# A change to a kernel

A Trainium2 kernel in raw Bass. Each change is traced through the code before it is run; then its result is given, and at the end why.

## The inputs

From the reference program:

~~~python
D_MODEL = 1024
BATCH = 1
SEQ = 256
DEPTH = 2
HEAD_DIM = 64
NSA_HEADS = 8
NSA_GROUPS = 2
NSA_HPG = NSA_HEADS // NSA_GROUPS
CMP_LEN = 32
CMP_STRIDE = 16
CMP_HIDDEN = 256
SEL_BLK = 64
N_SEL = 16
WINDOW = 512
DSA_HEADS = 8
DSA_KV_RANK = 128
IDX_HEADS = 8
IDX_DIM = 64
DSA_TOPK = 256
DIFF_HEADS = 8
DIFF_DIM = 64
D_FF = 4 * D_MODEL
NUM_BUCKETS = 32
MAX_DISTANCE = 128
REL_HEADS = NSA_HEADS + DSA_HEADS
QBLK = 128
N_EVEN = (DEPTH + 1) // 2
N_ODD = DEPTH // 2
ALPHA = (2 * DEPTH) ** 0.25
BETA = (8 * DEPTH) ** -0.25
NEG_INF = -1e30
BIG = 1e9
EPS = 1e-5
NSA_Q = NSA_HEADS * HEAD_DIM
NSA_KV = 2 * NSA_GROUPS * HEAD_DIM
NSA_GATE = NSA_HEADS * 3
DSA_Q = DSA_HEADS * HEAD_DIM
EVEN_SIZES = (NSA_Q, NSA_KV, NSA_KV, NSA_KV, NSA_GATE, DSA_Q, DSA_KV_RANK, IDX_HEADS * IDX_DIM, IDX_DIM, IDX_HEADS)
EVEN_IN = sum(EVEN_SIZES)
EVEN_OUT = NSA_Q + DSA_HEADS * HEAD_DIM
ODD_IN = 3 * DIFF_HEADS * 2 * DIFF_DIM
ODD_OUT = DIFF_HEADS * 2 * DIFF_DIM
DEPTH_2 = 1
CONV_W = 5
def setup_inputs(seed=0):
    out = dict(first_inputs(seed))
    for name, value in second_inputs(seed + 1).items():
        if name != "x":
            out[name + "_2"] = value
    return out
def setup_inputs(seed=0):
    import zlib
    import numpy as np
    out = dict(_drawn_inputs(seed))
    spreads = {}
    factors = {'nsa_pe_k': 19.988,
     'dsa_kv_norm': 8.0,
     'diff_subln': 8.0,
     'dn_out_norm_2': 11.687,
     'q_norm_2': 27.356,
     'k_norm_2': 27.284,
     'norm_mix_post_2': 3.6,
     'norm_mlp_pre_2': 13.642,
     'norm_mlp_post_2': 51.804}
    for name, (base, spread) in spreads.items():
        noise = np.random.default_rng([zlib.crc32(name.encode()), seed]).standard_normal(out[name].shape)
        drawn = base * np.exp(spread * noise) if base else spread * noise
        out[name] = __import__('jax').numpy.asarray(drawn.astype(out[name].dtype))
    for name, factor in factors.items():
        out[name] = (out[name] * factor).astype(out[name].dtype)
    return out
~~~

## The kernel

This version passes the check below. Parts that the changes do not touch are left out, as marked.

~~~python
import math
from contextlib import ExitStack
from functools import partial
import numpy as np
import concourse.bass as bass
from concourse import mybir
F32 = mybir.dt.float32
F32R = mybir.dt.float32r
ALU = mybir.AluOpType
ACT = mybir.ActivationFunctionType
AX_X = mybir.AxisListType.X
ROOTS = "natural_log_exp_and_others"
P = 128
D = 1024
KT = D // P
SEQ = 256
QT = SEQ // P
DFF = 4 * D
META = 16
# ... lines 20 to 29 left out
SCALE = 64 ** -0.5
# ... lines 31 to 57 left out
    at = np.where(dist >= 0, t5_bucket(dist), NUM_BUCKETS)
# ... lines 59 to 92 left out
class Signal:
# ... lines 94 to 104 left out
    def up(self, *name):
        self.counts[self.on] += 1
        if name:
            self.also(*name)
        return self.sems[self.on], 1
    def also(self, *name):
        here = (self.sems[self.on], self.counts[self.on])
        assert self.counting or self.told[name][1] == here[1], name
        self.told[name] = here
    def at(self, *name):
        return self.told.get(name, (None, 1)) if self.counting else self.told[name]
# ... lines 116 to 122 left out
    def up(self, name):
        if name not in self.sems:
            self.sems[name] = self.ctx.enter_context(self.nc.semaphore(f"in_{name}"))
        self.counts[name] = self.counts.get(name, 0) + 1
        return self.sems[name], 16
    def at(self, name, times=1):
        return self.sems.get(name), 16 * times
# ... lines 130 to 136 left out
    def take(self, e, name, signal, *told, hold=False):
        i = self.free.pop(0)
        if self.emptied[i] is not None:
            of, what = self.emptied[i]
            e.wait_ge(*of.at(*what))
        self.emptied[i] = (signal, told)
        self.by_name[name] = i
        if not hold:
            self.free.append(i)
        return self.t[i]
# ... lines 147 to 158 left out
        self.at, self.top = 0, 0
    def take(self, name, *shape, rows=P, dtype=F32, at=None):
        n = int(np.prod(shape))
        if at is None:
            at, self.at = self.at, self.at + -(-n // 8) * 8
        assert self.base + 4 * (at + n) <= self.end, (name, at, n, (self.end - self.base) // 4)
        self.top = max(self.top, at + n)
        t = self.nc.alloc_sbuf_tensor_at(name, [P, n], dtype, offset=self.base + 4 * at)
        a = t[0:rows, :]
        if len(shape) == 2:
            return a.rearrange("p (a b) -> p a b", a=shape[0])
        if len(shape) == 3:
            return a.rearrange("p (a b c) -> p a b c", a=shape[0], b=shape[1])
        return a
# ... lines 173 to 213 left out
        at, n = at_n
        w = w[:, at * n:at * n + n, :]
    return np.ascontiguousarray(w).reshape(P, -1)
def program(nc, I, out):
    ctx = ExitStack()
    with ctx:
        mem = Memory(nc)
        pe, act, vec, pool = (Signal(nc, ctx, n) for n in ("tensor", "scalar", "vector", "gpsimd"))
# ... lines 222 to 227 left out
        eps6 = mem.take("eps6", 1)
# ... lines 229 to 260 left out
        bias = mem.take("bias", 16, SEQ)
# ... lines 262 to 320 left out
        after = late_at + (6 + 2 * LEVELS) * P
        a_log_row, dtb_row = mem.take("a_log_row", 8, at=after), mem.take("dtb_row", 8, at=after + 8)
        qk_norm_row = mem.take("qk_norm_row", 2, 64, at=after + 16)
# ... lines 324 to 445 left out
        def rsqrt(e, dst, src, scale, eps, *told):
            n = src.shape[0]
            e.activation(dst, src, ACT.Ln, bias=eps[0:n, 0:1], scale=scale).then_inc(*act.up())
            e.wait_ge(*act.now())
            e.activation(dst, dst, ACT.Exp, scale=-0.5).then_inc(*act.up(*told))
# ... lines 451 to 663 left out
        def pair_copy(e, dst, name, i0, scale=1.0):
# ... lines 665 to 672 left out
        def ev_scalar(e):
# ... lines 674 to 692 left out
            for t in range(QT):
                e.activation(sq[:, t, :], ps.of(("kv", t))[:, 0:P], ACT.Square, accum_out=stats[:, 0, t:t + 1]).then_inc(
# ... lines 695 to 774 left out
        def ev_vector(e):
# ... lines 776 to 778 left out
            e.memset(eps6, 1e-6).then_inc(*vec.up("ones"))
# ... lines 780 to 864 left out
            e.tensor_reduce(cst[:, 0, :], z, AX_X, ALU.max).then_inc(*vec.up())
# ... lines 866 to 868 left out
            e.tensor_tensor(z, z, cst[:, 0, :].unsqueeze(2).broadcast_to([P, QT * 8, NCMP]), ALU.subtract).then_inc(
                *vec.up("pc_max"))
            e.wait_ge(*act.at("pc"))
            e.tensor_reduce(cst[:, 1, :], z, AX_X, ALU.add).then_inc(*vec.up())
# ... lines 873 to 880 left out
            e.tensor_tensor(z, z, cst[:, 3, :].unsqueeze(2).broadcast_to([P, QT * 8, NCMP]), ALU.mult).then_inc(
# ... lines 882 to 892 left out
        def ev_gpsimd(e):
# ... lines 894 to 913 left out
            e.wait_ge(*landed.at("bias", 2))
            e.tensor_copy(bc[:, 0:8, 0:first], bias[:, 0:8, P + CMP_LEN - 1::CMP_STRIDE]).then_inc(*pool.up())
            e.tensor_copy(bc[:, 8:16, :], bias[:, 0:8, CMP_LEN - 1::CMP_STRIDE][:, :, 0:NCMP]).then_inc(*pool.up("bc"))
# ... lines 917 to 1125 left out
        def attention_scalar(e):
            def turn_copy(u):
                unit_turn_scalar(e, u, slot_free(u, pe, "values"))
            for d in range(8):
# ... lines 1130 to 1138 left out
                if d >= 1:
                    if d < 3:
                        e.wait_ge(*pe.at("product", "dq1", d - 1))
                        e.activation(dqT[:, d + 1, :], ps.of(("dq1", d - 1))[:, 0:SEQ], ACT.Copy, scale=SCALE).then_inc(
# ... lines 1143 to 1184 left out
        def attention_vector(e):
# ... lines 1186 to 1202 left out
            def mask_bias(h):
                if h < 8:
                    if h >= 2:
                        e.wait_ge(*vec.at("z", DSA0 + h - 2))
                    e.tensor_tensor(dbias[:, h % 2, 0:P], bias[:, 8 + h, P:SEQ], taken[:, 0:P], ALU.add).then_inc(
# ... lines 1208 to 1269 left out
        def attention_gpsimd(e):
            def mask_bias(h):
                e.tensor_tensor(dbias[:, h % 2, P:UC], bias[:, 8 + h, :], taken[:, P:UC], ALU.add).then_inc(
# ... lines 1273 to 1307 left out
        def feature_high(e, by, tag, t, i, dst, halves_, at, rows=P):
# ... lines 1309 to 1311 left out
        def feature_low(e, tag, t, i, dst, halves_, at, rows=P):
# ... lines 1313 to 1328 left out
        def norm_scalar(e, tag, c0):
            g, b = mod_cols[:, 0, :], mod_cols[:, 1, :]
            for t in range(QT):
# ... lines 1332 to 1338 left out
                e.activation(n_tok[:, t, 512:D], y_tmp[:, t, 512:D], ACT.Identity, scale=rstd, bias=shift).then_inc(
# ... lines 1340 to 1355 left out
        def add_half(e, tag, t, half, x_ready=None):
# ... lines 1357 to 1364 left out
        def residual_half(e, tag, sub, t, half, x_ready=None):
# ... lines 1366 to 1446 left out
        def mlp_scalar(e, tag, base, tmp, beside={}):
            end = len(WEIGHTS)
            round_weights(e, base + 2)
            for step in range(N_UP + LAG):
                if step < N_UP:
# ... lines 1452 to 1458 left out
                    e.activation(r_, r_, ACT.Square).then_inc(*act.up())
# ... lines 1460 to 1566 left out
        def diff_scalar(e):
            def copy_pair(i, part):
# ... lines 1569 to 1574 left out
                e.activation(dst[:, s:s + 2, :], ps.of(("pair", i, part))[:, :].rearrange("p (a b) -> p a b", a=2),
                             ACT.Copy, scale=SCALE if part == 0 else 1.0).then_inc(*act.up("pair", i, part))
# ... lines 1577 to 1626 left out
        def diff_vector(e):
# ... lines 1628 to 1631 left out
            def pair_norm(i):
                e.wait_ge(*act.at("o_root", i))
                e.tensor_tensor(o_tok[:, i % 2].rearrange("p (a b) -> p a b", a=4),
                                ps.of(("o2", i))[:, :].rearrange("p (a b) -> p a b", a=4),
                                o_st[:, i % 2, 1].unsqueeze(2).broadcast_to([P, 4, P]), ALU.mult).then_inc(
# ... lines 1637 to 1646 left out
            e.tensor_reduce(lam_c[:, 0:2], lam_p.rearrange("p (a d) -> p a d", a=2), AX_X, ALU.add).then_inc(
# ... lines 1648 to 1691 left out
        mem.at = after_cols
# ... lines 1693 to 1703 left out
        kv_tok = mem.take("kv_tok", 3, 2, 512)
        z_tok = mem.take("z_tok", QT, 512)
        aqk_at = mem.at
        aqk = mem.take("aqk", 3, 10, 64)
        assert mem.at <= late_at, (mem.at, late_at)
        BUFS = ("a", "qk", "aT", "qk_last", "x", "xT", "w", "bv", "bek", "kdec", "qdec", "s")
        mem.at = two_at
# ... lines 1711 to 1713 left out
        assert mem.at <= two_at + KT * L2 + D + 12 * (L2 + 4)
# ... lines 1715 to 1720 left out
        meta_bufs = [{**{n: mem.take(f"d{d}_{n}_meta", 4, META, at=early_at[d] + 3 * 512 + i * 64)
                         for i, n in enumerate(("a", "aT", "w"))},
                      "x": mem.take(f"d{d}_x_meta", 8, META, at=early_at[d] + 3 * 512 + 3 * 64),
# ... lines 1724 to 1727 left out
        mem.at = phase_base + 4640
        aT = mem.take("aT", 4, SEQ)
        akT = mem.take("akT", 2, L2)
        rot_at = mem.at
# ... lines 1732 to 1739 stand in the diff
        za = [mem.take(f"za{i}", 2, L2, at=aqk_at + i * 2 * L2) for i in range(2)]
        paT = [mem.take(f"paT{i}", 2, UC, at=(rot_at, aqk_at + 4 * L2)[i]) for i in range(2)]
        ast = [mem.take(f"ast{i}", 2, 4, at=rot_at + 2 * UC + 8 * i) for i in range(2)]
        assert 4 * L2 + 2 * UC <= 3 * 10 * 64 and 2 * QT * 4 * 64 <= 2 * UC + 32 + 480
# ... lines 1744 to 1755 stand in the diff
        post_mlp = mem.take("post_mlp", D)
        st3 = mem.take("st3", QT, 16)
        relu_end = mem.take("relu_end", 2, 512)
        post_mix = mem.take("post_mix", D, at=after + 336)
# ... lines 1760 to 1762 left out
        EVERY = slice(0, L2)
        def rows_of(t):
            return slice(TOK_AT[t], TOK_AT[t] + TT_ROWS[t])
        mix_pre = col("mix_pre", 0, KT)
        def meta_tensor(e):
            features_tensor(e, "b2", 2, meta_n, (act, act), META, act)
        def meta_norm_scalar(e):
            e.wait_ge(*landed.at("late", LATE))
            e.activation(meta_n, meta_x, ACT.Square, accum_out=rms[0:META, 0, 2:3]).then_inc(*act.up())
            e.wait_ge(*act.now())
            rsqrt(e, rms[0:META, 1, 2:3], rms[0:META, 0, 2:3], 1.0 / D, eps6)
            e.wait_ge(*act.now())
            e.activation(meta_n, meta_x, ACT.Copy, scale=rms[0:META, 1, 2:3]).then_inc(*act.up("normed", "b2", 2))
# ... lines 1776 to 1785 left out
        def two_norms_scalar(e):
            for t in range(QT):
# ... lines 1788 to 1792 left out
                e.activation(n_tok[:, t, 0:512], x_tok[:, t, 0:512], ACT.Square, accum_out=sums[:, 0:1]).then_inc(*act.up())
                e.wait_ge(*act.now())
                e.activation(stats[:, t, 20:21], sums[:, 0:1], ACT.Identity, bias=eps6, scale=1.0 / D).then_inc(*act.up())
                e.wait_ge(*vec.at("x", "m1", t, 1))
                e.activation(n_tok[:, t, 512:D], x_tok[:, t, 512:D], ACT.Square, accum_out=sums[:, 1:2]).then_inc(*act.up())
# ... lines 1798 to 1811 left out
        def two_norms_vector(e):
# ... lines 1813 to 1827 left out
            def second_norm(t):
                e.wait_ge(*act.at("rms", t))
                e.tensor_scalar(n_tok[:, t, 512:D], x_tok[:, t, 512:D], rms[:, 1, t:t + 1], None, ALU.mult).then_inc(
# ... lines 1831 to 1867 left out
        def rows_tensor(e, kv):
            for t in (2, 0, 1):
# ... lines 1870 to 1874 left out
                m.then_inc(*pe.up("kv_tok", kv, t))
        def rows_scalar(e, kv):
            for t in (2, 0, 1):
                r = TT_ROWS[t]
                e.wait_ge(*pe.at("kv_tok", kv, t))
                e.activation(kv_tok[0:r, t, kv, :], ps.of(("kv_tok", kv, t))[0:r, :], ACT.Copy).then_inc(
                    *act.up("kv_tok", kv, t))
        def in_tensor(e, axial, ahead):
# ... lines 1883 to 1901 left out
            for t in range(3):
                b = ps.take(e, ("akv", t), act, "akv", t)
                m = token_product3(e, weights(IN2 + 6), CW, w_split, slice(TOK_AT[t], TOK_AT[t] + P), b[:, 0:CW])
                m.then_inc(*pe.up("akv", t))
            pe.also("used", IN2 + 6)
# ... lines 1907 to 1909 left out
            steps_of(ahead, 1)
            rows_product(e, IN2 + 8, "aq1")
            steps_of(ahead, 2)
# ... lines 1913 to 1923 stand in the diff
                e.activation(conv[:, i, 0:L2], ps.of(("sums", i))[:, 0:L2], ACT.Ln, bias=eps6[:, 0:1]).then_inc(*act.up("ln", i))
            grp = slice(4 * g4, 4 * g4 + 4)
            e.wait_ge(*act.now())
            e.activation(conv[:, grp, 0:L2], conv[:, grp, 0:L2], ACT.Exp, scale=-0.5).then_inc(*act.up("rsqrt", g4))
        def in_scalar(e, axial, ahead):
# ... lines 1929 to 1933 left out
            def silu(g4):
                grp = slice(4 * g4, 4 * g4 + 4)
# ... lines 1936 to 1946 left out
            for t in range(3):
                r = TT_ROWS[t]
                b = ps.of(("akv", t))
                e.wait_ge(*pe.at("akv", t))
                e.activation(aqk[0:r, t, 8:10, :], b[0:r, 0:P].rearrange("p (h d) -> p h d", d=64), ACT.Copy).then_inc(*act.up())
                e.activation(av[0:r, t, :], b[0:r, P:CW], ACT.Copy).then_inc(*act.up("akv", t))
# ... lines 1953 to 1960 stand in the diff
            e.wait_ge(*vec.at("g_abs"))
            e.activation(st2[:, :, 16:24], st2[:, :, 16:24], ACT.Exp, scale=-1.0).then_inc(*act.up())
            e.wait_ge(*act.now())
            e.activation(st2[:, :, 16:24], st2[:, :, 16:24], ACT.Ln, bias=ones[:, 0:1]).then_inc(*act.up("g_ln"))
            for half in range(2):
                round_weights(e, IN2 + 9 + half)
                e.wait_ge(*pe.at(f"aq{half}"))
                e.activation(aqk[:, 0:2, 4 * half:4 * half + 4, :],
# ... lines 1969 to 1975 stand in the diff
            for half in range(2):
                e.wait_ge(*pe.at(f"z{half}"))
                e.activation(z_tok[:, :, half * CW:(half + 1) * CW], ps.of(f"z{half}")[:, :].rearrange("p (t n) -> p t n", t=2),
                             ACT.Silu).then_inc(*act.up(f"z{half}"))
# ... lines 1980 to 1995 stand in the diff
                tap = lambda i, j: col("conv", j * 12 + i)
# ... lines 1997 to 2018 left out
                c.then_inc(*(vec.up("ba") if t == 2 else vec.up()))
# ... lines 2020 to 2026 stand in the diff
                if g4 == 0:
# ... lines 2028 to 2035 left out
            e.tensor_tensor(g_, g_, dtb_row.unsqueeze(1).broadcast_to([P, 3, 8]), ALU.add).then_inc(*vec.up())
# ... lines 2037 to 2046 left out
            e.wait_ge(*vec.now())
            e.tensor_tensor(g_, g_, ex_row.unsqueeze(1).broadcast_to([P, 3, 8]), ALU.mult).then_inc(*vec.up("bg"))
# ... lines 2049 to 2054 stand in the diff
            sum_queries_vector(e, 1)
            steps_of(ahead, 1)
            lower_weights(e, OUT2)
        def in_gpsimd(e):
# ... lines 2059 to 2061 left out
            turn_tables_gpsimd(e)
            for g4 in (1, 0):
# ... lines 2064 to 2072 stand in the diff
                decay_gpsimd(e, d, d)
            for d in range(2):
# ... lines 2075 to 2077 left out
        def steps_of(axial, n):
            for _ in range(n):
                next(axial)
# ... lines 2081 to 2083 left out
        def wide(a):
            return a.unsqueeze(1).broadcast_to([a.shape[0], 4, a.shape[1]])
        def by_head(b, C, n=None):
            return b[0:C, :].rearrange("p (h c) -> p h c", h=4)[:, :, 0:C if n is None else n]
        def per_head(c):
            return c.unsqueeze(2).broadcast_to([c.shape[0], 4, P])
        def by_half(b, rows, n, at=0, groups=4):
            return b[rows, at:at + groups * HALF].rearrange("p (g c) -> p g c", g=groups)[:, :, 0:n]
        def halves_of(k, B, C, real, back):
            if not real:
                return (slice(0, C),), None, None, B["x"][0:C], B["w"][0:C, :, 0:C]
# ... lines 2095 to 2099 left out
        before = {(0, 0): (0, 2), (0, 1): (0, 0), (1, 1): (1, 2), (1, 0): (1, 1)}
        def delta_tensor(e, d, t, first):
# ... lines 2102 to 2108 left out
            at = lambda h: slice(h * HALF, h * HALF + N)
            g = ba[0:C, t, 8 + 4 * d:12 + 4 * d]
            four = lambda b: [b[0:C, h * P:h * P + C] for h in range(4)]
            b = ps.take(e, ("gc", k), act, "e_tot_in", k)
# ... lines 2113 to 2119 stand in the diff
            e.matmul(b[0:C, 0:4], M1, g, start=True, stop=True)
            e.matmul(b[:, 4:8], ones[0:C, :], g, start=True, stop=True).then_inc(*pe.up("gc", k))
# ... lines 2122 to 2217 left out
        def delta_scalar(e, d, t, first):
# ... lines 2219 to 2226 left out
            def scaled_rows(name, kv, scale, *told):
                for h in range(4):
                    e.activation(B[name][0:C, h, :], kv_tok[0:C, t, kv, tok(h)], ACT.Copy, scale=scale[0:C, h:h + 1]).then_inc(
# ... lines 2230 to 2236 left out
            e.activation(B["w"][0:C, :, 0:n], gc[0:C].unsqueeze(2).broadcast_to([C, 4, n]), ACT.Copy).then_inc(*act.up("w", k))
# ... lines 2238 to 2256 left out
            for l in range(1, n_levels):
                if l == rows_level:
                    if not first:
                        e.wait_ge(*pe.at("s", (d, 2)))
                    e.wait_ge(*vec.at("bg", k))
                    if real:
                        scaled_rows("bv", 1, beta)
                    else:
                        scaled_rows("bv", 1, beta, "rows", k)
                yield
# ... lines 2267 to 2284 left out
        def delta_vector(e, d, t, first):
# ... lines 2286 to 2339 left out
            for l in range(1, n_levels):
# ... lines 2341 to 2344 left out
                else:
                    e.tensor_tensor(ws, by_half(b, slice(0, C), N), level(l, 1 - back, slice(0, C)), ALU.mult).then_inc(*vec.up("w", k, l))
# ... lines 2347 to 2356 left out
                elif l == n_levels - 1:
                    e.tensor_tensor(xs[:, 4:8, :], xs[:, 4:8, :], by_half(b, slice(0, C), N, 4 * HALF), ALU.subtract).then_inc(
                        *vec.up("xT", k, l))
                elif turns(real, l):
                    e.tensor_tensor(xs[:, 0:4, :], xs[:, 0:4, :], by_half(b, slice(0, C), N), ALU.subtract).then_inc(*vec.up("x", k, l))
                    turn_inverse(l)
                else:
                    e.tensor_tensor(xs, xs, by_half(b, slice(0, C), N, 0, 8), ALU.subtract).then_inc(*vec.up("x", k, l))
# ... lines 2365 to 2382 left out
            if real:
# ... lines 2384 to 2386 left out
                vec.also("s", k)
            else:
# ... lines 2389 to 2395 stand in the diff
                    live.append(ahead if k == (0, 0) else chunks(*k, k[1] == 2 or k[0] == k[1]))
                waiting = [c for c in waiting if c[1] > n]
                steps, done, left = (0 if n == 0 else 2 if n < 5 else 1), 0, []
# ... lines 2399 to 2404 stand in the diff
                live = left
                n += 1
            for _ in axial:
                pass
        AXIAL = [(pair, t) for pair in range(4) for t in range(QT)]
        def axial_tensor(e):
            for step in range(len(AXIAL) + 2):
                u = step - 2
                if u >= 0:
                    pair, t = AXIAL[u]
                    g = pair // 2
                    if t == 0:
                        ps.take(e, ("heads2", pair), vec, "o", "axial", 4 + pair, hold=True)
# ... lines 2418 to 2424 left out
                    if t == 1:
                        pe.also("heads2", pair)
# ... lines 2427 to 2429 left out
                if 0 <= u < len(AXIAL):
                    for i in range(2):
# ... lines 2432 to 2436 left out
                        e.transpose(b[0:META, 2 * P:3 * P], z[:, SEQ:L2], ident).then_inc(*pe.up("aturn", u, i))
                    yield
                u = step
                if u < len(AXIAL):
                    pair, t = AXIAL[u]
# ... lines 2442 to 2447 stand in the diff
                                 start=True, stop=True).then_inc(*pe.up("alogits", u, i))
                    yield
        def axial_scalar(e):
            for step in range(len(AXIAL) + 2):
                u = step - 2
                if u >= 0:
                    if u % 2:
                        head_out_scalar(e, 4 + u // 2, ("heads2", u // 2), "axial")
                    yield
                u = step - 1
                if 0 <= u < len(AXIAL):
                    if u >= 2:
                        e.wait_ge(*pe.at("avalues", u - 2))
                    for i in range(2):
# ... lines 2462 to 2464 left out
                        e.activation(p_[0:META, SEQ:UC], b[0:META, SEQ:UC], ACT.Copy).then_inc(
# ... lines 2466 to 2468 left out
                if u < len(AXIAL):
# ... lines 2470 to 2474 left out
                    for i in range(2):
                        h = 2 * pair + i
                        e.activation(z[:, i, :], ps.of(("alogits", u, i))[:, 0:L2], ACT.Exp, bias=st[:, i, 0:1],
                                     scale=q_len(t, h, 1), accum_out=st[:, i, 1:2]).then_inc(*act.up("ae", u, i))
# ... lines 2479 to 2482 left out
        def turn_keys_tensor(e):
            b = ps.take(e, "akT", act, "akT")
            e.wait_ge(*pool.at("rot_k"))
            for t in range(3):
                r = TT_ROWS[t]
                m = e.transpose(b[:, t * P:t * P + r], rot_k[0:r, t].rearrange("p a b -> p (a b)"), ident[0:r, 0:r])
            m.then_inc(*pe.up("akT"))
        def turn_queries_tensor(e, half):
            b = ps.take(e, ("aT", half), act, "aT", half)
            e.wait_ge(*pool.at("rot", half))
            for i in range(2):
                for t in range(QT):
                    m = e.transpose(b[:, i * SEQ + t * P:i * SEQ + (t + 1) * P],
                                    rot[:, t, 2 * i:2 * i + 2, :].rearrange("p a b -> p (a b)"), ident)
            m.then_inc(*pe.up("aT", half))
        def square_queries_scalar(e, half):
# ... lines 2499 to 2501 left out
            e.activation(sqk, aqk[:, 0:2, 4 * half:4 * half + 4, :], ACT.Square).then_inc(*act.up("query_square", half))
        def copy_keys_scalar(e):
            b = ps.of("akT")
            e.wait_ge(*pe.at("akT"))
            for g in range(2):
                for half in range(2):
                    c = e.activation(akT[HALVES[half], g, :], b[HALVES[g], 0:L2], ACT.Copy)
                    c.then_inc(*(act.up("akT") if g and half else act.up()))
        def copy_queries_scalar(e, half):
# ... lines 2511 to 2524 stand in the diff
            e.wait_ge(*pool.now())
            e.wait_ge(*act.at("w", (d, t)))
            e.memset(buf[d, t]["xT"][HALVES[1 - back], :, HALVES[back]], 0.0).then_inc(*pool.up("blank", (d, t)))
        def decay_gpsimd(e, d, t):
            B = buf[d, t]
            e.wait_ge(*pool.now())
# ... lines 2531 to 2539 stand in the diff
                e.tensor_tensor(split(turn_table[:, :, i, :]), split(rope[:, 0:2, 32 * trig:32 * trig + 32]),
                                row[:, :, s, :].unsqueeze(1).broadcast_to([P, 2, 2, 16]), ALU.mult).then_inc(*pool.up())
            pool.also("tables")
# ... lines 2543 to 2563 stand in the diff
            lo_hi = lambda v: [turned(v)[:, :, :, i, :] for i in range(2)]
            trig = lambda t, i: rope[0:TT_ROWS[t], t, 32 * i:32 * i + 32].rearrange("p (a d) -> p a d", a=2).unsqueeze(1).broadcast_to(
                [TT_ROWS[t], 2, 2, 16])
            tmp = lambda t, i: sqk_k[0:TT_ROWS[t], t, :, 32 * i:32 * i + 32].rearrange("p n (a d) -> p n a d", a=2)
            e.wait_ge(*vec.at("key_sum"))
            e.wait_ge(*pool.at("key_scaled"))
            for t in range(3):
                lo_, hi_ = lo_hi(aqk[0:TT_ROWS[t], t, 8:10, :])
                e.tensor_tensor(tmp(t, 0), hi_, trig(t, 1), ALU.mult).then_inc(*pool.up())
                e.tensor_tensor(tmp(t, 1), lo_, trig(t, 1), ALU.mult).then_inc(*pool.up())
            for t in range(3):
                (lo_, hi_), (o_lo, o_hi) = lo_hi(aqk[0:TT_ROWS[t], t, 8:10, :]), lo_hi(rot_k[0:TT_ROWS[t], t])
                e.tensor_tensor(o_lo, lo_, trig(t, 0), ALU.mult).then_inc(*pool.up())
                e.tensor_tensor(o_hi, hi_, trig(t, 0), ALU.mult).then_inc(*pool.up())
            pool.also("key_cos")
# ... lines 2579 to 2583 left out
            pool.also("rot_k")
        def rotate_queries_gpsimd(e, half):
            hs = slice(4 * half, 4 * half + 4)
            turned = lambda v: v.rearrange("p n (a s d) -> p n a s d", a=2, s=2)
# ... lines 2588 to 2593 stand in the diff
            for t in range(QT):
                lo_, hi_ = lo_hi(aqk[:, t, hs, :])
                e.tensor_tensor(tmp(t, 0), hi_, table(t, 1), ALU.mult).then_inc(*pool.up())
                e.tensor_tensor(tmp(t, 1), lo_, table(t, 3), ALU.mult).then_inc(*pool.up())
            if half:
                e.wait_ge(*pe.at("aT", 0))
            for t in range(QT):
                (lo_, hi_), (o_lo, o_hi) = lo_hi(aqk[:, t, hs, :]), lo_hi(rot[:, t])
                e.tensor_tensor(o_lo, lo_, table(t, 0), ALU.mult).then_inc(*pool.up())
                e.tensor_tensor(o_hi, hi_, table(t, 2), ALU.mult).then_inc(*pool.up())
            pool.also("query_cos", half)
            e.wait_ge(*pool.at("query_cos", half))
            for t in range(QT):
                o_lo, o_hi = lo_hi(rot[:, t])
                e.tensor_tensor(o_lo, o_lo, tmp(t, 0), ALU.subtract).then_inc(*pool.up())
                e.tensor_tensor(o_hi, o_hi, tmp(t, 1), ALU.add).then_inc(*pool.up())
            pool.also("rot", half)
        def axial_vector(e):
            for step in range(len(AXIAL) + 2):
                u = step - 2
                if u >= 0:
                    if u % 2:
                        head_out_vector(e, 4 + u // 2, ("heads2", u // 2), "axial")
# ... lines 2617 to 2621 left out
                if u < len(AXIAL):
                    pair, t = AXIAL[u]
                    st = ast[u % 2]
                    for i in range(2):
# ... lines 2626 to 2633 stand in the diff
                        e.wait_ge(*act.at("ae", u, i))
                        e.reciprocal(st[:, i, 2:3], st[:, i, 1:2]).then_inc(*vec.up("arecip", u, i))
# ... lines 2636 to 2638 left out
        def end_tensor(e):
            out_begin(e, "y2")
            for n, i in enumerate((2, 3)):
                e.wait_ge(*vec.at("o", "axial", 2 * i + 1))
                out_step(e, "y2", OUT2 + n, heads_of(i), n == 0)
# ... lines 2644 to 2651 left out
            out_tail(e, "y2", (OUT2 + 2, OUT2 + 3), (heads_of(0), heads_of(1)))
            for t in range(QT):
                for half in range(2):
                    ps.give(("y2", t, half))
            for t in range(QT):
                keep_running(e, IDLE["y2"][t], "y2", t)
                for i in range(2):
                    b = ps.take(e, ("T", "y2", t, i), END_PUTS[t][i], "h_put", "y2", t, i)
                    e.wait_ge(*vec.at("post", "y2", t, i))
                    for k in range(4):
                        m = e.transpose(b[:, tok(k)], x_tok[:, t, (4 * i + k) * P:(4 * i + k + 1) * P], ident)
                    m.then_inc(*pe.up("T", "y2", t, i))
            keep_running(e, IDLE["y2"][QT], "y2", QT)
            mlp_tensor(e, "m2", MLP2, {}, "y2")
        def dn_group(t):
            return slice(None), slice(0, 4), tok(t)
        def post_norm_scalar(e, tag, t, beside=()):
            st = st3[:, t, :]
            for half in range(2):
# ... lines 2671 to 2681 stand in the diff
            else:
                e.activation(st[:, 3:4], st[:, 3:4], ACT.Exp, scale=-0.5, bias=st[:, 10:11]).then_inc(*act.up("post_root", tag, t))
        def mlp_length_scalar(e):
            for t in range(QT):
                st = st3[:, t, :]
                e.wait_ge(*vec.at("post", "y2", t, 1))
                e.activation(n_end[:, t, :], x_tok[:, t, :], ACT.Square, accum_out=st[:, 8:9]).then_inc(*act.up())
                e.wait_ge(*act.now())
                e.activation(st[:, 9:10], st[:, 8:9], ACT.Ln, bias=eps6[:, 0:1], scale=1.0 / D).then_inc(*act.up())
# ... lines 2691 to 2694 left out
                e.activation(st[:, 11:12], st[:, 11:12], ACT.Copy, scale=1.0 / D).then_inc(*act.up("mlp_length", t))
        def end_scalar(e):
            mlp_pre = col("mlp_pre", 0, KT)
            for t in range(QT):
                e.wait_ge(*vec.at("dn_sum", t))
                rsqrt(e, st2[:, t, 4:8], st2[:, t, 0:4], 1.0 / P, eps6, "dn_root", t)
# ... lines 2701 to 2707 left out
            for t in range(QT):
                post_norm_scalar(e, "y2", t, [partial(feature_puts, e, act, "y2", 0, 0, h_end, 0, mlp_pre, None, P)] if t else ())
            feature_high(e, act, "y2", 0, 0, h_end, x_split, 0)
            feature_puts(e, act, "y2", 0, 1, h_end, 0, mlp_pre, None, P)
            feature_high(e, act, "y2", 0, 1, h_end, x_split, 0)
            for i in range(2):
                feature_high(e, vec, "y2", 1, i, h_end, x_split, P)
# ... lines 2715 to 2718 left out
        def post_norm_vector(e, tag, which, t):
            st = st3[:, t, :]
            e.wait_ge(*landed.at("post", which + 1))
            for half in range(2):
                cs = half_cols(half)
# ... lines 2724 to 2731 stand in the diff
                cs = half_cols(half)
                e.wait_ge(*vec.at("gained", tag, t, half))
                e.scalar_tensor_tensor(x_tok[:, t, cs], n_end[:, t, cs], st[:, 3:4], x_tok[:, t, cs], ALU.mult, ALU.add).then_inc(
                    *vec.up("post", tag, t, half))
        def end_vector(e):
            for t in range(QT):
# ... lines 2738 to 2742 left out
                e.tensor_reduce(s0, osq, AX_X, ALU.add).then_inc(*vec.up("dn_sum", t))
                e.wait_ge(*act.at("dn_root", t))
                e.tensor_tensor(o4, o4, s1.unsqueeze(2).broadcast_to([P, 4, P]), ALU.mult).then_inc(*vec.up())
# ... lines 2746 to 2765 left out
        def tensor(e):
# ... lines 2767 to 2778 left out
            pe.stage("two")
# ... lines 2780 to 2786 stand in the diff
            e.preload_act_table_set(ROOTS)
# ... lines 2788 to 2804 left out
            axial, ahead = axial_scalar(e), delta_scalar(e, 0, 0, True)
# ... lines 2806 to 2812 stand in the diff
        def vector(e):
# ... lines 2814 to 2819 left out
            mlp_vector(e, "m0", MLP0, relu_tmp, BETWEEN0, {13: partial(new_residual, tag="y0", ln_uses=1, t=0), 14: residual_and_modulation})
# ... lines 2821 to 2828 left out
            mlp_vector(e, "m1", MLP1, relu_tmp, BETWEEN1,
                       {**{6 + t: partial(new_residual, tag="y1", ln_uses=3, t=t) for t in range(QT)}, 16: meta_low_vector})
# ... lines 2831 to 2833 left out
            axial, ahead = axial_vector(e), delta_vector(e, 0, 0, True)
# ... lines 2835 to 2859 left out
        def mixer_loads(e):
            e.dma_start(bias, I["bias_by_distance"][:, :, :]).then_inc(*landed.up("bias"))
            e.dma_start(ukT, I["ukT"][:, :, :]).then_inc(*landed.up("bias"))
# ... lines 2863 to 2871 left out
        def late_loads(e):
# ... lines 2873 to 2876 left out
            e.dma_start(qk_norm_row[:, 0, :], I["q_norm_2"][0].partition_broadcast(P)).then_inc(*landed.up("late"))
            e.dma_start(qk_norm_row[:, 1, :], I["k_norm_2"][0].partition_broadcast(P)).then_inc(*landed.up("late"))
# ... lines 2879 to 2967 left out
~~~

## The check

Each version is built for the chip and then run in the instruction-level simulator with its race detector on. The run must end, and the outputs must be finite and agree with the reference within bounds. A version can fail by a data race, a semaphore race, a deadlock, NaN or inf, wrong values, a read of memory that it has not written, or a refusal by the build. The simulator fills memory that was never written with NaN and refuses most reads of bytes that still belong to an earlier tile.

## Change 1, to the kernel above

~~~diff
--- before.py
+++ after.py
@@ -1732,8 +1732,8 @@
         rot = mem.take("rot", QT, 4, 64)
         sqk = mem.take("sqk", QT, 4, 64)
         mem.at = rot_at + 2 * UC + 32 + 480
-        q_sum = mem.take("q_sum", 2, QT, 4)
-        q_scale = mem.take("q_scale", 2, QT, 4)
+        squares = mem.take("squares", 22)
+        roots = mem.take("roots", 22)
         o_acc = mem.take("o_acc", QT, 512)
         dst_ = {(d, t): mem.take(f"d{d}{t}_st", 6, 4) for d in range(2) for t in range(3)}
         assert mem.at <= phase_base + 4640 + 2 * SLOT
@@ -1744,12 +1744,9 @@
         mem.at = late_at + 6 * P + (2 * JOIN + 1) * HALF
         rot_k = mem.take("rot_k", 3, 2, 64)
         sqk_k = mem.take("sqk_k", 3, 2, 64)
-        k_sum = mem.take("k_sum", 3, 2)
-        k_root = mem.take("k_root", 3, 2)
-        eps64 = mem.take("eps64", 1)
         assert mem.at <= after
         turn_table = mem.take("turn_table", QT, 4, 32, at=two_at - 320)
-        q_len = lambda t, h, n: q_scale[:, h // 4, t, h % 4:h % 4 + n]
+        q_len = lambda t, h, n: roots[:, 6 + 8 * (h // 4) + 4 * t + h % 4:6 + 8 * (h // 4) + 4 * t + h % 4 + n]
         mem.at = after_cols
         n_end = mem.take("n_end", QT, D)
         h_end = mem.take("h_end", KT, SEQ)
@@ -1913,11 +1910,10 @@
             rows_product(e, IN2 + 9, "z0")
             rows_tensor(e, 0)
             steps_of(ahead, 1)
-            turn_keys_tensor(e)
             turn_queries_tensor(e, 0)
             rows_product(e, IN2 + 10, "z1")
             rows_tensor(e, 1)
-            turn_queries_tensor(e, 1)
+            turn_keys_tensor(e)
         def norm_logs(e, g4):
             for i in range(4 * g4, 4 * g4 + 4):
                 e.wait_ge(*pe.at("sums", i))
@@ -1953,8 +1949,6 @@
             e.preload_act_table_set(ROOTS)
             norm_logs(e, 1)
             norm_logs(e, 0)
-            e.wait_ge(*vec.at("key_sum"))
-            rsqrt(e, k_root.rearrange("p a b -> p (a b)"), k_sum.rearrange("p a b -> p (a b)"), 1.0 / 64, eps6, "key_root")
             e.activation(ex_row, a_log_row, ACT.Exp).then_inc(*act.up("a_log"))
             e.wait_ge(*vec.at("b_max"))
             e.activation(st2[:, :, 8:16], st2[:, :, 8:16], ACT.Exp, scale=-1.0).then_inc(*act.up("b_exp"))
@@ -1969,7 +1963,9 @@
                              ps.of(f"aq{half}")[:, :].rearrange("p (t h d) -> p t h d", t=2, d=64), ACT.Copy).then_inc(*act.up(f"aq{half}"))
                 if half == 0:
                     square_queries_scalar(e, 0)
+                    square_keys_scalar(e)
                     steps_of(ahead, 1)
+                    roots_scalar(e, 0)
             steps_of(ahead, 2)
             square_queries_scalar(e, 1)
             silu(2)
@@ -1980,16 +1976,9 @@
                 if half == 0:
                     rows_scalar(e, 0)
                     steps_of(ahead, 1)
-                    copy_keys_scalar(e)
                     copy_queries_scalar(e, 0)
                     round_weights(e, OUT2)
             e.preload_act_table_set(ROOTS)
-            rows_scalar(e, 1)
-            e.wait_ge(*vec.at("query_sum", 0))
-            e.wait_ge(*vec.at("query_sum", 1))
-            flat = lambda a: a.rearrange("p h t n -> p (h t n)")
-            rsqrt(e, flat(q_scale), flat(q_sum), 1.0, eps64, "q_scale")
-            copy_queries_scalar(e, 1)
         def in_vector(e, axial, ahead):
             def taps(g4):
                 group = range(4 * g4, 4 * g4 + 4)
@@ -2020,7 +2009,6 @@
             for c in range(IN2 + 6, IN2 + 9):
                 lower_weights(e, c)
             taps(2)
-            sum_keys_vector(e)
             for g4 in (1, 0):
                 grp = slice(4 * g4, 4 * g4 + 4)
                 e.wait_ge(*act.at("rsqrt", g4))
@@ -2049,6 +2037,7 @@
             lower_weights(e, IN2 + 9)
             steps_of(ahead, 1)
             sum_queries_vector(e, 0)
+            sum_keys_vector(e)
             steps_of(ahead, 1)
             lower_weights(e, IN2 + 10)
             steps_of(ahead, 1)
@@ -2064,9 +2053,9 @@
                 e.wait_ge(*act.at("silu", g4))
                 for i in range(4 * g4, 4 * g4 + 4):
                     e.tensor_tensor(conv[:, i, 0:L2], cT[:, i, :], cT[:, i, :], ALU.mult).then_inc(*pool.up("square", i))
+            rotate_queries_gpsimd(e, 0)
             rotate_keys_gpsimd(e)
-            for half in range(2):
-                rotate_queries_gpsimd(e, half)
+            rotate_queries_gpsimd(e, 1)
             for d in range(2):
                 blank_gpsimd(e, d, d)
             for d in range(2):
@@ -2113,7 +2102,6 @@
             e.wait_ge(*vec.at("bg"))
             if t == 2:
                 e.wait_ge(*landed.at("late", LATE))
-                e.wait_ge(*act.at("kv_tok", 1, 1))
                 e.wait_ge(*low_made(IN2 + 10))
             elif not first:
                 e.wait_ge(*low_made(OUT2 + 1))
@@ -2389,7 +2377,7 @@
                 e.tensor_copy(S, by_head(b, P)).then_inc(*vec.up("s", k))
             yield
         CHUNKS = (((0, 2), 0), ((1, 2), 0), ((0, 0), 0), ((1, 1), 0), ((0, 1), 4), ((1, 0), 4))
-        def beside_axial(chunks, axial, ahead):
+        def beside_axial(chunks, axial, ahead, behind_meta=(), behind_first=()):
             live, waiting, n = [], list(CHUNKS), 0
             while live or waiting:
                 for k, start in [c for c in waiting if c[1] == n]:
@@ -2399,6 +2387,8 @@
                 for i, c in enumerate(live):
                     if next(c, "end") != "end":
                         left.append(c)
+                    for work in (behind_meta if (n, i) == (0, 1) else behind_first if (n, i) == (0, 3) else ()):
+                        work()
                     while done * len(live) < steps * (i + 1):
                         next(axial, None)
                         done += 1
@@ -2442,6 +2432,8 @@
                     for i in range(2):
                         ps.take(e, ("alogits", u, i), act, "ae", u, i)
                     if u == 0:
+                        e.wait_ge(*act.at("akT"))
+                    if u == 4:
                         e.wait_ge(*act.at("aT", 1))
                     for i, lo in enumerate(HALVES):
                         e.matmul(ps.of(("alogits", u, i))[:, 0:L2], aT[lo, pair, tok(t)], akT[lo, pair // 2, :],
@@ -2511,14 +2503,24 @@
             e.wait_ge(*pe.at("aT", half))
             e.activation(aT[:, 2 * half:2 * half + 2, :], ps.of(("aT", half))[:, :].rearrange("p (a b) -> p a b", a=2),
                          ACT.Copy).then_inc(*act.up("aT", half))
+        def square_keys_scalar(e):
+            e.activation(sqk_k[:, 0:2], aqk[:, 0:2, 8:10, :], ACT.Square).then_inc(*act.up())
+            e.activation(sqk_k[0:META, 2], aqk[0:META, 2, 8:10, :], ACT.Square).then_inc(*act.up("key_square"))
+        def roots_scalar(e, half):
+            at = slice(14, 22) if half else slice(0, 14)
+            if half:
+                e.wait_ge(*vec.at("query_sum", 1))
+            else:
+                e.wait_ge(*vec.at("key_sum"))
+            rsqrt(e, roots[:, at], squares[:, at], 1.0 / 64, eps6, "roots", half)
         def sum_keys_vector(e):
-            e.wait_ge(*pool.at("key_square"))
-            e.tensor_reduce(k_sum[:, 0:2, :].rearrange("p a b -> p (a b)"), sqk_k[:, 0:2].rearrange("p a b c -> p (a b) c"), AX_X,
-                            ALU.add).then_inc(*vec.up())
-            e.tensor_reduce(k_sum[0:META, 2, :], sqk_k[0:META, 2], AX_X, ALU.add).then_inc(*vec.up("key_sum"))
+            e.wait_ge(*pool.at("blank_sums"))
+            e.wait_ge(*act.at("key_square"))
+            e.tensor_reduce(squares[:, 0:4], sqk_k[:, 0:2].rearrange("p a b c -> p (a b) c"), AX_X, ALU.add).then_inc(*vec.up())
+            e.tensor_reduce(squares[0:META, 4:6], sqk_k[0:META, 2], AX_X, ALU.add).then_inc(*vec.up("key_sum"))
         def sum_queries_vector(e, half):
             e.wait_ge(*act.at("query_square", half))
-            e.tensor_reduce(q_sum[:, half].rearrange("p a b -> p (a b)"), sqk.rearrange("p a b c -> p (a b) c"), AX_X,
+            e.tensor_reduce(squares[:, 6 + 8 * half:14 + 8 * half], sqk.rearrange("p a b c -> p (a b) c"), AX_X,
                             ALU.add).then_inc(*vec.up("query_sum", half))
         def blank_gpsimd(e, d, t):
             back = d
@@ -2531,9 +2533,9 @@
             e.wait_ge(*act.at("qdec", (d, t)))
             e.tensor_tensor(B["qdec"], B["qdec"], cT[:, 0:4, rows_of(t)], ALU.mult).then_inc(*pool.up("qdec", (d, t)))
         def turn_tables_gpsimd(e):
-            e.memset(k_sum, 1.0).then_inc(*pool.up("key_blank"))
-            e.memset(eps64, 64 * 1e-6).then_inc(*pool.up())
             e.wait_ge(*landed.at("late", LATE))
+            e.tensor_scalar(qk_norm_row[:, 0, :], qk_norm_row[:, 0, :], SCALE, None, ALU.mult).then_inc(*pool.up("scaled_row"))
+            e.wait_ge(*pool.at("scaled_row"))
             row = qk_norm_row[:, 0, :].rearrange("p (a s d) -> p a s d", a=2, s=2)
             for i, (trig, s) in enumerate(((0, 0), (1, 1), (0, 1), (1, 0))):
                 split = lambda v: v.rearrange("p t (a d) -> p t a d", a=2)
@@ -2543,21 +2545,17 @@
         def rotate_keys_gpsimd(e):
             both = (slice(0, P), slice(0, 2)), (slice(0, META), slice(2, 3))
             keys = [aqk[r, t, 8:10, :] for r, t in both]
-            e.wait_ge(*act.at("akv", 2))
-            for (r, t), k_ in zip(both, keys):
-                e.tensor_tensor(sqk_k[r, t], k_, k_, ALU.mult).then_inc(*pool.up())
-            pool.also("key_square")
-            e.wait_ge(*pool.at("key_square"))
+            e.wait_ge(*act.at("key_square"))
             for (r, t), k_ in zip(both, keys):
                 n, m = k_.shape[0], k_.shape[1]
                 e.tensor_tensor(k_, k_, qk_norm_row[r, 1:2, :].unsqueeze(1).broadcast_to([n, m, 2, 64]), ALU.mult).then_inc(
                     *pool.up())
             pool.also("key_gained")
-            e.wait_ge(*act.at("key_root"))
+            e.wait_ge(*act.at("roots", 0))
             e.wait_ge(*pool.at("key_gained"))
             for (r, t), k_ in zip(both, keys):
                 n, m = k_.shape[0], k_.shape[1]
-                e.tensor_tensor(k_, k_, k_root[r, t, :].unsqueeze(3).broadcast_to([n, m, 2, 64]), ALU.mult).then_inc(
+                e.tensor_tensor(k_, k_, roots[:, 0:6].rearrange("p (a b) -> p a b", a=3)[r, t, :].unsqueeze(3).broadcast_to([n, m, 2, 64]), ALU.mult).then_inc(
                     *pool.up())
             pool.also("key_scaled")
             turned = lambda v: v.rearrange("p n (a s d) -> p n a s d", a=2, s=2)
@@ -2588,6 +2586,8 @@
             lo_hi = lambda v: [turned(v)[:, :, :, i, :] for i in range(2)]
             table = lambda t, i: turn_table[:, t, i, :].rearrange("p (a d) -> p a d", a=2).unsqueeze(1).broadcast_to([P, 4, 2, 16])
             tmp = lambda t, i: sqk[:, t, :, 32 * i:32 * i + 32].rearrange("p n (a d) -> p n a d", a=2)
+            if half == 0:
+                e.memset(squares[:, 4:6], 1.0).then_inc(*pool.up("blank_sums"))
             e.wait_ge(*pool.at("tables"))
             e.wait_ge(*act.at(f"aq{half}"))
             e.wait_ge(*vec.at("query_sum", half))
@@ -2626,8 +2626,8 @@
                         e.wait_ge(*pe.at("alogits", u, i))
                         e.tensor_reduce(st[:, i, 0:1], ps.of(("alogits", u, i))[:, 0:L2], AX_X, ALU.max, negate=True).then_inc(*vec.up())
                     e.wait_ge(*vec.now())
-                    if u == 0:
-                        e.wait_ge(*act.at("q_scale"))
+                    if u % 4 == 0:
+                        e.wait_ge(*act.at("roots", u // 4))
                     e.tensor_tensor(st[:, :, 0:1], st[:, :, 0:1], q_len(t, 2 * pair, 2).unsqueeze(2), ALU.mult).then_inc(
                         *vec.up("amax", u))
                     for i in range(2):
@@ -2671,11 +2671,14 @@
                 e.wait_ge(*pe.at("out" if half else "out_half", tag, t))
                 c = e.activation(relu_end[:, half, :], ps.of((tag, t, half))[:, :], ACT.Square, accum_out=st[:, half:half + 1])
                 c.then_inc(*act.up("post_sq", tag, t, half))
+                if half == 0:
+                    scale = 1.0 / D if tag == "y2" else st[:, 11:12]
+                    e.wait_ge(*act.at("post_sq", tag, t, 0))
+                    e.activation(st[:, 2:3], st[:, 0:1], ACT.Identity, bias=eps6[:, 0:1], scale=scale).then_inc(*act.up())
             for work in beside:
                 work()
-            e.wait_ge(*vec.at("post_sum", tag, t))
-            scale = 1.0 / D if tag == "y2" else st[:, 11:12]
-            e.activation(st[:, 3:4], st[:, 2:3], ACT.Ln, bias=eps6[:, 0:1], scale=scale).then_inc(*act.up())
+            e.wait_ge(*act.at("post_sq", tag, t, 1))
+            e.activation(st[:, 3:4], st[:, 1:2], ACT.Ln, bias=st[:, 2:3], scale=scale).then_inc(*act.up())
             e.wait_ge(*act.now())
             if tag == "y2":
                 e.activation(st[:, 3:4], st[:, 3:4], ACT.Exp, scale=-0.5).then_inc(*act.up("post_root", tag, t))
@@ -2724,8 +2727,6 @@
                 e.wait_ge(*act.at("post_sq", tag, t, half))
                 e.tensor_tensor(n_end[:, t, cs], ps.of((tag, t, half))[:, :], post[which][:, cs], ALU.mult).then_inc(
                     *vec.up("gained", tag, t, half))
-            e.tensor_scalar(st[:, 2:3], st[:, 0:1], st[:, 1:2], None, ALU.add).then_inc(*vec.up("post_sum", tag, t))
-            for half in range(2):
                 vec.also("y", tag, t, half)
             e.wait_ge(*act.at("post_root", tag, t))
             for half in range(2):
@@ -2780,7 +2781,7 @@
             axial, ahead = axial_tensor(e), delta_tensor(e, 0, 0, True)
             in_tensor(e, axial, ahead)
             pe.stage("delta")
-            beside_axial(lambda *chunk: delta_tensor(e, *chunk), axial, ahead)
+            beside_axial(lambda *chunk: delta_tensor(e, *chunk), axial, ahead, (), [partial(turn_queries_tensor, e, 1)])
             pe.stage("end")
             end_tensor(e)
         def scalar(e):
@@ -2806,7 +2807,8 @@
             in_scalar(e, axial, ahead)
             e.wait_ge(*act.now())
             act.stage("delta")
-            beside_axial(lambda *chunk: delta_scalar(e, *chunk), axial, ahead)
+            beside_axial(lambda *chunk: delta_scalar(e, *chunk), axial, ahead, [partial(rows_scalar, e, 1)],
+                         [partial(copy_keys_scalar, e), partial(roots_scalar, e, 1), partial(copy_queries_scalar, e, 1)])
             e.wait_ge(*act.now())
             act.stage("end")
             end_scalar(e)
~~~

### Trace

1. The hunks in order.
- Allocation: `q_sum`/`q_scale` (16 floats each) become `squares`/`roots` (22, padded to 24); `k_sum`, `k_root`, `eps64` go; `q_len` indexes `roots`.
- `in_tensor`: keys are turned after `rows_tensor(e, 1)`; query half 1 leaves.
- `in_scalar`: the key and joint roots leave; `square_keys_scalar` and `roots_scalar(0)` enter; rows 1, key copy and query copy 1 leave.
- `in_vector`: `sum_keys_vector` follows `sum_queries_vector(e, 0)`.
- `in_gpsimd`: order becomes queries 0, keys, queries 1.
- `delta_tensor`: the wait on `("kv_tok", 1, 1)` goes.
- `beside_axial`: work is hooked at (n, i) = (0, 1) and (0, 3).
- Axial: waits become `akT` at u=0, `aT 1` at u=4, `roots` at u=0 and 4.
- Helpers: squares, sums, roots, tables and key rotation are rewritten.
- Post norm: the vector sum becomes two scalar activations; `y` is told earlier.
- `tensor` and `scalar` pass the hooked work.

2. Space. From `aT`: 1024 + 544 + 1280 (768 + 32 + 480, taking UC = 384 from the 256-wide `P:UC`) + 48 + 1024 + 144 = 4064 floats, formerly 4048. The bound is `2 * SLOT`, and SLOT is not printed. Growth is 64 bytes. The late region shrinks.

3. Are the columns of `squares` right? Keys give (t, head) to 0:4, and the meta rows give 4:6. Query half h goes to 6+8h..13+8h, ordered `(a b)` = 4t + head. `q_len` reads 6 + 8(h//4) + 4t + h%4. For h=6, t=1 that is 20, inside half 1's 14:22. The key multiply views `roots[:, 0:6]` as three pairs, so t=2 takes 4:6. The layouts agree.

4. Scale. Formerly the query root was rsqrt(sum + 64e-6), which is 1/8 of rsqrt(sum/64 + 1e-6). Now the root is the larger one, and `qk_norm_row[:, 0, :]` is multiplied by SCALE = 1/8 before the tables are built, with a wait on `scaled_row`. The 1/8 moves into `aT`, so logits times `q_len` are unchanged. The row is multiplied once, after the load wait.

5. Unwritten rows. Does `roots_scalar(0)` read rows 16 to 127 of columns 4:6 unwritten? `e.memset(squares[:, 4:6], 1.0)` tells `blank_sums`; `sum_keys_vector` waits on it and then writes rows 0:16. The scalar engine waits on `key_sum`, a later vector count than `query_sum 0`, so all 14 columns are covered. Half 1 waits on `query_sum 1`.

6. Does the memset hit an earlier occupant? Gpsimd reaches it after the `silu` waits of both groups, deep inside the second mixer. Which older tile lay there is left out; no printed line shows a live one.

7. Key path. `square_keys_scalar` follows `square_queries_scalar(0)`, whose own waits are left out, and reads `aqk[..., 8:10]`, copied earlier on the scalar engine. Gpsimd scales the keys in place only after `key_square`, so the read precedes. It overwrites `sqk_k` as scratch only after `vec.at("key_sum")`, still present. The removed gpsimd wait on `akv` is implied by the later count of `key_square`.

8. A cycle around `roots_scalar(0)`? Scalar waits on `key_sum`; vector needs `blank_sums`, `query_square 0` and `key_square`. Gpsimd issues the memset before any wait of queries 0, and both squares come before the scalar wait. One vector `ahead` step stands before the sums, and one scalar `ahead` step stands before the wait. That chain does not close on itself in the printed lines.

9. Gpsimd order. Queries 0 need `tables`, `aq0`, `query_sum 0`. Keys need `roots 0`. Queries 1 need `aq1`, `query_sum 1` and `pe.at("aT", 0)`. Tensor issues `turn_queries_tensor(e, 0)` before z1 and before `turn_keys_tensor`, so its wait on `rot_k` comes after the transpose gpsimd waits for. No inversion here.

10. Overlays. `paT0` lies on `rot` and part of `sqk`; `ast` at +768 lies on `sqk[:, 1]`; `za` lies on `aqk`. The wait on `aT 1` formerly stood before the first logits; can u=0 now overwrite them while gpsimd still rotates half 1? At n=0 `steps` is 0, so no axial step is traced before the hooks end. Tensor issues `turn_queries_tensor(e, 1)` at (0, 3), which waits on `rot 1`, and the u=0 logits follow on that queue. Vector writes `ast` only after `pe.at("alogits", u, i)`. The tensor-engine page of the Trainium skill says matmuls start and complete in program order, so that signal carries gpsimd's end. `paT0` is written by the scalar engine after its own `pe.at("aT", 1)` wait in the copy.

11. `aT` and `akT`. For u = 0..3 the pair is 0 or 1, columns written by `copy_queries_scalar(0)`; `akT` comes after it, with `act.now()` waited at the stage change. At u=4 (pair 2) `aT 1` is awaited. `roots` is awaited at u//4 = 0 and 1, matching h 0..3 and 4..7.

12. The removed `kv_tok` wait. Kept, it would block: tensor chunk (0, 2) would need rows 1, which scalar now copies after the first step of (1, 2). Rows kv=1 feed `scaled_rows("bv", 1, beta)` on the scalar engine, inside the level loop. Chunk (0, 0) is i=2, so its next step follows the rows hook at i=1. How many yields precede the loop for (0, 2) is left out, as are the same-engine waits before that read.

13. PSUM rotation. Taking eight banks in strict turn, number `akT` 0: kv rows are -3..-1, z1 -4, `aT 0` -5. Later take 5 reuses a kv bank, and take 8 reuses `akT`'s. Takes 1 to 4 need only things scalar has already emptied. If the two meta chunks take at most four, the rows hook frees takes 5 to 7. Take 8 inside chunk (1, 1) would need `akT` copied after scalar's own (1, 1) step; whether that happens depends on takes per step, which are left out. `aT 1` itself is safe, since `copy_keys_scalar` precedes its copy.

14. Tables. `roots_scalar(0)` runs between the ROOTS preload and `silu(2)`; `roots_scalar(1)` follows the second preload. Both use Ln and Exp of that set, and Square and Copy run with it already.

15. Post norm. `st[:, 2:3]` = scale·st0 + eps, then Ln(scale·st1 + st2): the same value. Column 2 is written before `post_sq 1` is counted, and that count is awaited. `scale` is bound at half 0. For the MLP tag, `st[:, 11:12]` was written earlier by scalar and its count lies below `post_sq 0`. Vector's `y` now follows each `gained`, which itself waits on that half's `post_sq`, so both readers of the bank are finished. The removed `post_sum` has no other printed waiter.

16. Weighing. The riskiest new access is the early `ast`, `paT0` and `za` writes, closed by `e.wait_ge(*pool.at("rot", half))` ahead of the logits on the tensor queue. The residual risks are a bank-rotation deadlock at n=0 and an unseen same-engine read of the value rows. No printed line shows a fault, so a pass is the forecast.

Verdict before the run: it passes the check (chance of passing: 71 in 100).

### Result

The version failed with a data race.

~~~text
RaceCondition: Single-core race (core 0)
WRITE(squares_202) without proper synchronization with prior op READ(low2_123) which is PE instruction #4389, but this WRITE is only synchronized with PE instructions through #4353.
Prior Instruction I-5218 :  PE Matmult out=[dt.float32@bank3_set:[[512, 128], [1, 272]]] in=[dt.float32r@act_high_63_set+816:[[4224, 128], [1, 272]], dt.float32r@low2_123_set+768:[[2048, 128], [1, 128]]] start_tensor_calc=False stop_tensor_calc=False tile_size=(128, 128) tile_position=(0, 0) 
Current Instruction I-12562 :  PL Memset out=[dt.float32@squares_202_set+4:[[22, 128], [1, 2]]] mode=Const constant=1065353216  update:S[gpsimd_two]++1
~~~

## Trying a fix

The message sets Pool's memset I-12562, columns 4 and 5 of `squares`, against PE's matmul I-5218, which reads the older `low2` tile on the same bytes. That matmul is PE's #4389; Pool is synchronized only through #4353. Pool reaches the memset after the `silu` waits of groups 1 and 0, before its waits on `tables`, `aq0` and `query_sum`. The 272-column product is likely one of group 2's. Moving `rotate_queries_gpsimd(e, 0)` first with this memset at its head set it off. Formerly these bytes, in `q_sum`, were first written by vector after `query_square` 0. The memset can take that same order. Placed after the `query_sum` wait it inherits it through vector and scalar; `aq0` alone would miss any left-out wait in `square_queries_scalar`. The other printed writes of `squares` and `roots` already follow `query_square` 0.

~~~diff
--- before.py
+++ after.py
@@ -2587,9 +2587,9 @@
             table = lambda t, i: turn_table[:, t, i, :].rearrange("p (a d) -> p a d", a=2).unsqueeze(1).broadcast_to([P, 4, 2, 16])
             tmp = lambda t, i: sqk[:, t, :, 32 * i:32 * i + 32].rearrange("p n (a d) -> p n a d", a=2)
-            if half == 0:
-                e.memset(squares[:, 4:6], 1.0).then_inc(*pool.up("blank_sums"))
             e.wait_ge(*pool.at("tables"))
             e.wait_ge(*act.at(f"aq{half}"))
             e.wait_ge(*vec.at("query_sum", half))
+            if half == 0:
+                e.memset(squares[:, 4:6], 1.0).then_inc(*pool.up("blank_sums"))
             for t in range(QT):
                 lo_, hi_ = lo_hi(aqk[:, t, hs, :])
~~~

The `query_sum` 0 wait carries the order under which vector formerly wrote the same bytes, so the memset should now follow PE's #4389. No cycle arises: vector issues `sum_queries_vector(e, 0)` before `sum_keys_vector`, the only waiter on `blank_sums`, and its columns 6:14 miss 4:6. Space and counts of increments stay the same. What remains is a second fault hidden by the first, chiefly in the bank rotation around the hooked work. Chance of passing: 80 in 100.

The patched version failed with a data race.

~~~text
RaceCondition: Single-core race (core 0)
READ(kv_tok_145) without proper synchronization with prior op WRITE(kv_tok_145) which is Activation instruction #648, but this READ is only synchronized with Activation instructions through #643.
Prior Instruction I-9526 : ACT Activation wait:S[tensor_two]>=45 out=[dt.float32@kv_tok_145_set+512:[[3072, 128], [1, 512]]] in=[dt.float32@bank6_set:[[512, 128], [1, 512]], 0, 1, 0] func=ActivationFunctionType.Copy  update:S[scalar_delta]++1
Current Instruction I-9530 : ACT Activation wait:S[vector_two]>=85 out=[dt.float32@d0_bv_155_set:[[512, 128], [1, 128]]] in=[dt.float32@kv_tok_145_set+512:[[3072, 128], [1, 128]], 0, dt.float32@ba_139_set:[[48, 128], [1, 1]], 0] func=ActivationFunctionType.Copy  update:S[scalar_delta]++1
  Fi
~~~

### A second try, on top of the first

The first fault is gone; another that it hid now shows. Activation I-9530, `scaled_rows("bv", 1, beta)` of chunk (0, 0), reads `kv_tok` at +512, which is t=0, kv=1. I-9526 in `rows_scalar` wrote it as Activation's #648; the reader, on the same engine, is synchronized only through #643. The message is cut after `Fi`. Change 1 moved `rows_scalar(e, 1)` from `in_scalar`, where `e.wait_ge(*act.now())` before `act.stage("delta")` covered it, to the hook at (0, 1). Chunk (0, 0) steps next, and its waits on `bg` and perhaps `s` do not cover the copies. Queue order is no completion. The reader has to wait for the told copy of its own t, so the wait goes into the `rows_level` branch, serving every chunk. The hooked `roots` likely reach scalar through vector's wait and `amax`.

~~~diff
--- before.py
+++ after.py
@@ -2248,4 +2248,5 @@
                         e.wait_ge(*pe.at("s", (d, 2)))
                     e.wait_ge(*vec.at("bg", k))
+                    e.wait_ge(*act.at("kv_tok", 1, t))
                     if real:
                         scaled_rows("bv", 1, beta)
~~~

Every `bv` read now waits for the count told by the copy of its own t, in the `delta` stage's semaphore, so the race closes. The wait would block only if a chunk reached `rows_level` before the hook on scalar's queue. The run raised no unwritten read from (0, 2) or (1, 2) ahead of it, so that looks unlikely. No increment is added. Left are faults later in the run: bank rotation, another reader of the hooked copies, and the rewritten post norm. Chance of passing: 77 in 100.

The patched version passed the check.

The last run confirms both changes together. The move of the memset was run alone and ended the first race; the wait on `kv_tok` was not tested alone, and the patched version was not run on a chip. They cure the races. The memset gives up its overlap with vector's query sum: `act.at("aq0")` likely puts it behind that product already, if the left-out lines of `in_tensor` issue the product before `aq0`, and the stricter place rests on left-out waits. The second try's "perhaps `s`" is false for chunk (0, 0): `delta_scalar(e, 0, 0, True)` makes `first` true. No other printed place needs mending.

## Why change 1 failed

The rule is the message's: a write must be ordered after an earlier read of its bytes. The Trainium skill's tensor-engine page says matmuls complete in program order, so one wait behind `pe.at("aq0")` covers every product before it. Such a wait stood ahead of the old first write.

The second rule is that a read must be ordered after the write it depends on, on one engine too: here by a wait that covers it or an explicit drain. Before the change, `act.now()` at the stage change supplied it.

The skill's overview calls unsynchronised access a real hazard, so a chip could multiply by 1.0 in place of weights; not run there.

The trace in hindsight. Step 6 asked the right question and closed it wrongly with "no printed line shows a live one". It took the `silu` waits of groups 1 and 0 as late enough, without asking which later products they leave unordered. Step 8 even recorded that gpsimd issues the memset "before any wait of queries 0", and used that only against a deadlock.

The printed `assert mem.at <= phase_base + 4640 + 2 * SLOT` hints that these tiles lie over two slots, so the waits ahead of a first write there had to be compared with the old ones.

Step 12 left the second risk open, and the run of the first try showed it as a race. The printed block before `scaled_rows("bv", 1, beta)` waited on no `kv_tok`, though the rows are now copied on the same engine among the chunks. Step 16 did list that read as a residual risk, but it named the wrong riskiest access: the memset that failed is nowhere in its list.

To carry over. When a change adds an earlier first write to a tile laid over bytes of an older tile, compare the waits ahead of it with those ahead of the old first write, and check that they cover every engine's last access to those bytes, here a tensor-engine read of a weight slot. When it moves a producer past a stage-wide wait, check that some wait still orders each reader after the write, on the same engine too, and add one where none does.
